# A change to a kernel

A Trainium2 kernel in Tile for eight cores. Each change is traced through the code before it is run; then its result is given, and at the end why.

## The inputs

From the reference program:

~~~python
D_MODEL = 1024
BATCH = 1
SEQ = 256
DEPTH = 2
GRID_W = 64
HEAD_DIM = 64
ATTN_HEADS = 8
ATTN_KV_HEADS = 2
ATTN_WIDTH = ATTN_HEADS * HEAD_DIM
KV_WIDTH = ATTN_KV_HEADS * HEAD_DIM
HY_HEADS = 4
HY_WIDTH = HY_HEADS * HEAD_DIM
HY_ORDER = 2
FN_GROUPS = 4
FN_WIDTH = FN_GROUPS * HEAD_DIM
D_MIX = ATTN_WIDTH + HY_WIDTH + FN_WIDTH
HY_PROJ = (HY_ORDER + 1) * HY_WIDTH
IN_COLS = ATTN_WIDTH + 2 * KV_WIDTH + HY_PROJ + FN_WIDTH
Q_BLOCK = 128
ROPE_THETA = 10000.0
SHORT_CONV = 3
HY_BANDS = 8
HY_POS_FEATS = 1 + 2 * HY_BANDS
HY_FILTER_WIDTH = 64
HY_FILTERS = HY_ORDER * 2 * HY_WIDTH
HY_FAST_DECAY_PCT = 0.3
HY_SLOW_DECAY_PCT = 1.5
HY_DECAY_TARGET = 1e-2
PEER_KEYS = 128
PEER_EXPERTS = PEER_KEYS * PEER_KEYS
PEER_HEADS = 8
PEER_DK = 256
PEER_TOPK = 16
PEER_TOKEN_BLOCK = 128
EPS = 1e-6
kernel_name = 'hybrid_attn_hyena_fnet_peer_encoder'
~~~

The reference program's inputs, by name, type and shape, before any split over the cores:

~~~text
x: bfloat16 [1, 256, 1024]
norm1_g: bfloat16 [2, 1024]
w_in: bfloat16 [2, 1024, 1792]
q_norm_g: bfloat16 [2, 64]
k_norm_g: bfloat16 [2, 64]
hy_conv_w: bfloat16 [2, 3, 768]
hy_conv_b: bfloat16 [2, 768]
hy_w1: bfloat16 [2, 17, 64]
hy_b1: bfloat16 [2, 64]
hy_freq1: bfloat16 [2, 64]
hy_w2: bfloat16 [2, 64, 64]
hy_b2: bfloat16 [2, 64]
hy_freq2: bfloat16 [2, 64]
hy_w3: bfloat16 [2, 64, 1024]
hy_bias: bfloat16 [2, 2, 256]
fn_w: bfloat16 [2, 4, 64, 64]
fn_b: bfloat16 [2, 256]
mix_norm_g: bfloat16 [2, 1024]
w_out: bfloat16 [2, 1024, 1024]
norm2_g: bfloat16 [2, 1024]
peer_w_query: bfloat16 [2, 1024, 2048]
peer_sub_keys: bfloat16 [2, 2, 8, 128, 128]
peer_u: bfloat16 [2, 16384, 1024]
peer_v: bfloat16 [2, 16384, 1024]
final_g: bfloat16 [1024]
~~~

## The kernel

This version passes the check below. Parts that the changes do not touch are left out, as marked.

~~~python
import math
import numpy as np
import ml_dtypes
import concourse.bass as bass
from concourse import mybir
from concourse.kernels.custom_comms.mesh import tile_mesh_allgather_device, tile_mesh_alltoall_device
BF = mybir.dt.bfloat16
F32 = mybir.dt.float32
U16 = mybir.dt.uint16
OP = mybir.AluOpType
AF = mybir.ActivationFunctionType
AX = mybir.AxisListType
G8 = [list(range(8))]
EPS = 1e-6
ALL = ("core_a", "core_b", "hbm")
def input_shard_spec():
    return {
        "peer_u": (None, ALL, None),
        "peer_v": (None, ALL, None),
        "w_out": (None, None, ALL),
        "peer_w_query": (None, None, ALL),
        "peer_sub_keys": (None, None, ALL, None, None),
        "fn_w": (None, ("core_a", "core_b"), None, "hbm"),
        "fn_b": (None, ALL),
        "hy_bias": (None, None, ALL),
    }
def consts():
# ... lines 28 to 45 left out
    iota = np.tile(np.arange(128)[None], (128, 1))
    gi = np.zeros((128, 4)); gi[:64, 0] = 1 / 512; gi[:64, 1] = 1 / 512; gi[64:96, 2] = 1 / 256; gi[96:, 3] = 1 / 256
    on = np.ones((128, 128))
# ... lines 49 to 52 left out
    col = np.tile(np.arange(64), 4).astype(np.float64)
# ... lines 54 to 67 left out
def kernel(tc, ins, outs):
    nc = tc.nc
    C = {k: nc.inline_tensor(v, name="cst_" + k) for k, v in consts().items()}
    pid = nc.sync.partition_id()
    pools = []
    def pool(name, bufs=1, **kw):
        p = tc.tile_pool(name=name, bufs=bufs, **kw)
        pools.append(p)
        return p.__enter__()
# ... lines 77 to 81 left out
    ps = pool("ps", space=bass.MemoryType.PSUM)
    cnt = [0]
    def acc(shape, dt=F32):
        cnt[0] += 1
        return ps.tile(shape, dt, tag="acc", bufs=4, name=f"acc{cnt[0]}")
    def trp(shape, dt=BF, tag="tr"):
        cnt[0] += 1
        return ps.tile(shape, dt, tag=tag, bufs=2, name=f"{tag}{cnt[0]}")
    def st(shape, dt, tag, bufs=1, p=None):
        cnt[0] += 1
        return (p or sp).tile(shape, dt, tag=tag, bufs=bufs, name=f"{tag}_{cnt[0]}")
    V, S, T, GP = nc.vector, nc.scalar, nc.tensor, nc.gpsimd
# ... lines 94 to 96 left out
    SLOW = dict(allow_slow_non_contiguous=True)
    W = [dict() for _ in range(2)]
# ... lines 99 to 104 left out
    mats = cp.tile([128, 900], BF, name="mats")
# ... lines 106 to 109 left out
    w1f = cp.tile([17, 2, 64], F32, name="w1f")
    w1 = cp.tile([17, 2, 64], BF, name="w1")
    dma2(out=w1[:], in_=ins["hy_w1"].rearrange("l k c -> k l c"))
    zt = cp.tile([17, 256], F32, name="zt")
    dma2(out=zt[:], in_=C["z"][:, :])
    bb = cp.tile([128, 4], BF, name="bb")
    for i, n in enumerate(("hy_b1", "hy_freq1", "hy_b2", "hy_freq2")):
        dma3(out=bb[:, i:i + 1], in_=ins[n].rearrange("l k -> (l k)").unsqueeze(1), **SLOW)
    w2 = cp.tile([128, 64], BF, name="w2")
    dma3(out=w2[:], in_=ins["hy_w2"].rearrange("l k c -> (l k) c"))
    w2f = cp.tile([128, 128], F32, name="w2f")
    GP.memset(w2f[:], 0.0)
    def wp_win(l):
        W[l]["win"] = wp.tile([128, 8, 352], BF, name=f"win{l}")
        return W[l]["win"]
    def load_win(l, q1, p1, q2, p2):
        w = W[l]
        wi = ins["w_in"][l].rearrange("(k p) c -> p k c", p=128)
        win = w.get("win") or wp_win(l)
        q1(out=win[:, :, 0:64], in_=wi[:, :, bass.ds(p1 * 64, 64)])
        q2(out=win[:, :, 64:128], in_=wi[:, :, bass.ds(512 + (p2 // 4) * 64, 64)])
        q1(out=win[:, :, 128:192], in_=wi[:, :, bass.ds(640 + (p1 // 4) * 64, 64)])
        for j in range(3):
            q, pp = ((q2, p2), (q1, p1), (q2, p2))[j]
            q(out=win[:, :, 192 + 32 * j:224 + 32 * j], in_=wi[:, :, bass.ds(768 + 256 * j + pp * 32, 32)])
        q1(out=win[:, :, 288:352], in_=wi[:, :, bass.ds(1536 + (p1 // 2) * 64, 64)])
    load_win(0, dma, pid, dma, pid)
    qkg = cp.tile([128, 2, 2, 64], BF, name="qkg")
    dma(out=qkg[:, :, 0], in_=ins["q_norm_g"][:, :].partition_broadcast(128))
    dma(out=qkg[:, :, 1], in_=ins["k_norm_g"][:, :].partition_broadcast(128))
    ropet = cp.tile([128, 256], F32, name="ropet")
    dma(out=ropet[:], in_=C["rope"][:, :])
    decay = cp.tile([128, 2, 32], F32, name="decay")
    dma(out=decay[:], in_=C["decay"][:, :, bass.ds(pid * 32, 32)])
    w3 = cp.tile([128, 4, 32], BF, name="w3")
    dma(out=w3[:], in_=ins["hy_w3"].rearrange("l k (o c) -> (l k) o c", o=4)[:, :, bass.ds(pid * 32, 32)])
    hb = cp.tile([128, 2, 64], BF, name="hb")
    dma(out=hb[:], in_=ins["hy_bias"].rearrange("l o c -> l (o c)").partition_broadcast(128))
    cw = cp.tile([128, 2, 3, 3, 32], BF, name="cw")
# ... lines 149 to 151 left out
    NU = 5
    OB = 2
    def load_u0(k):
        u = st([128, 2, 1024], BF, "u", NU, up)
        dma(out=u[:], in_=ins["peer_u"][0, 256 * k:256 * k + 256].rearrange("(i p) d -> p i d", p=128))
        W[0].setdefault("u", []).append(u)
    load_u0(0)
    dft = cp.tile([128, 3, 2, 2, 256], BF, name="dft")
    dma(out=dft[:].rearrange("p a b c f -> p (a b c f)"), in_=C["dft"][:, :])
    FW, IV, FL = dft[:, 0], dft[:, 1], dft[:, 2]
    load_u0(1)
    xo = cp.tile([128, 2, 128], BF, name="xo")
    dma(out=xo[:], in_=x_in[:, bass.ds(pid * 128, 128)].rearrange("(t p) d -> p t d", p=128))
    cb = cp.tile([1, 2, 3, 32], BF, name="cb")
    dma(out=cb[:], in_=ins["hy_conv_b"].rearrange("l (a c) -> l a c", a=3)[:, :, bass.ds(pid * 32, 32)].unsqueeze(0))
    dd = cp.tile([64, 128], BF, name="dd")
    dma3(out=dd[:], in_=C["dd"][:, :])
    fnw = cp.tile([64, 2, 32], BF, name="fnw")
    dma3(out=fnw[:], in_=ins["fn_w"].rearrange("l o k c -> k (l o) c"))
    colb = cp.tile([128, 4], BF, name="colb")
# ... lines 172 to 177 left out
    col = cp.tile([128, 4], F32, name="col")
    grow = cp.tile([128, 4, 128], BF, name="grow")
# ... lines 180 to 182 left out
    sel = cp.tile([128, 16], BF, name="sel")
    dma(out=sel[:], in_=C["mats"][:, bass.ds(pid * 16, 16)])
    def load_mid(l):
        w = W[l]
        wo = ins["w_out"][l]
        w["wout"] = wt = wp.tile([128, 8, 128], BF, name=f"wout{l}")
        dma(out=wt[0:64], in_=wo[0:512].rearrange("(s p) c -> p s c", p=64))
        dma(out=wt[64:96], in_=wo[512:768].rearrange("(s p) c -> p s c", p=32))
        dma(out=wt[96:128], in_=wo[768:1024].rearrange("(s p) c -> p s c", p=32))
        w["wq"] = wq = st([128, 8, 256], BF, "wq")
        dma(out=wq[:], in_=ins["peer_w_query"][l].rearrange("(k p) c -> p k c", p=128))
        w["keys"] = kt = wp.tile([128, 2, 128], BF, name=f"keys{l}")
        dma(out=kt[:], in_=ins["peer_sub_keys"][l, :, 0].rearrange("a k d -> k a d"))
    turn = [0]
    class Exchange:
        def __init__(self, *outs):
            turn[0] ^= 1
            self.cm = tc.collective(replica_groups=G8, shared_outs=list(outs), sems=len(outs), stream="ab"[turn[0]])
            self.cc = self.cm.__enter__()
            self.sems = list(self.cc.sems)
            self.left = len(outs)
        def send(self, out, src, wait=True, **kw):
            sem = self.sems.pop(0)
            self.cc.remote_dma_broadcast_einops(out, src, remote_sem=sem, **kw)
            w = lambda: self.cc.wait_inc(sem, 16, acquire=[out])
            return w() if wait else w
        def gather(self, out, src, pat="R p f -> S p R f", wait=True):
            return self.send(out, src, wait, repeat=pat)
        def swap(self, out, src):
            self.send(out, src, rearrange="R P S F -> S P R F")
        def close(self):
            self.cm.__exit__(None, None, None)
    def hold(dst, src):
        GP.tensor_copy(dst, src)
    def load_u(l, ks, after=None):
        W[l].setdefault("u", [])
        for k in ks:
            u = st([128, 2, 1024], BF, "u", NU, up)
            if after is not None:
                hold(u[0:1, 0, 0:1], after)
            dma(out=u[:], in_=ins["peer_u"][l, 256 * k:256 * k + 256].rearrange("(i p) d -> p i d", p=128))
            W[l]["u"].append(u)
    def load_v(l, ks, after=None):
        W[l].setdefault("v", [])
        for k in ks:
            v = st([128, 4, 1024], BF, "v", 4, vp)
            if after is not None:
                hold(v[0:1, 0, 0:1], after)
            dma(out=v[:], in_=ins["peer_v"][l, 512 * k:512 * k + 512].rearrange("(i p) d -> p i d", p=128))
            W[l]["v"].append(v)
    nhalf = cp.tile([128, 16], F32, name="nhalf")
    GP.memset(nhalf[:], -0.5)
    def rsq(dst, src, n):
        GP.tensor_tensor(dst, src, nhalf[:, 0:n], OP.pow)
    def prep_small():
        tcs = cp.tile([128, 2, 2, 4, 64], F32, name="tcs")
        g4 = qkg[:].rearrange("p l q d -> p (l q) d")
        sw = qkg[:].rearrange("p l q (a h i) -> p (l q) a h i", a=2, h=2)
        for t in range(2):
            co = ropet[:, 64 * t:64 * t + 64]
            si = ropet[:, 128 + 64 * t:128 + 64 * t + 64]
            GP.tensor_tensor(tcs[:, t, 0], g4, co.unsqueeze(1).to_broadcast([128, 4, 64]), OP.mult)
            so = tcs[:, t, 1].rearrange("p q (a h i) -> p q a h i", a=2, h=2)
            sv = si.rearrange("p (a h i) -> p a h i", a=2, h=2)
            for h in range(2):
                GP.tensor_tensor(so[:, :, :, h], sw[:, :, :, 1 - h], sv[:, :, h].unsqueeze(1).to_broadcast([128, 4, 2, 16]), OP.mult)
        return tcs
    def prep_cd():
        a = trp([64, 2, 2, 32], F32, "uu")
        for l in range(2):
            for i in range(2):
                T.matmul(a[:, l, i], dd[:, 64 * i:64 * i + 64], fnw[:, l], start=True, stop=True)
        cdw = cp.tile([64, 2, 64], BF, name="cdw")
        V.tensor_copy(cdw[:], a[:].rearrange("p l a c -> p l (a c)"))
        return cdw
    spec = {}
    def prep_filter():
        GP.tensor_copy(w1f[:], w1[:])
        for l in range(2):
            GP.tensor_copy(w2f[64 * l:64 * l + 64, 64 * l:64 * l + 64], w2[64 * l:64 * l + 64, :])
        bbf = st([128, 4], F32, "bbf")
        GP.tensor_copy(bbf[:], bb[:])
        GP.tensor_scalar(bbf[:, 1:2], bbf[:, 1:2], 0.5 / math.pi, None, OP.mult)
        GP.tensor_scalar(bbf[:, 3:4], bbf[:, 3:4], 0.5 / math.pi, None, OP.mult)
        def sine(out, pre, b, f):
            u = st([128, 256], F32, "hs", 2)
            V.tensor_scalar(u[:], pre, bbf[:, b:b + 1], bbf[:, f:f + 1], OP.add, OP.mult)
            k = st([128, 256], F32, "hs", 2)
            V.tensor_scalar(k[:], u[:], 12582912.0, 12582912.0, OP.add, OP.subtract)
            V.tensor_tensor(u[:], u[:], k[:], OP.subtract)
            S.activation(out, u[:], AF.Sin, scale=6.283185)
# ... lines 274 to 278 left out
        h2 = st([128, 256], BF, "h2")
        a = trp([128, 256], F32, "uu"); T.matmul(a[:], w2f[:], h1[:], start=True, stop=True)
        yield
        sine(h2[:], a[:], 2, 3)
        yield
        h3 = st([128, 2, 2, 2, 2, 32], F32, "sco")
        a3 = [trp([128, 2, 4, 32], F32, "uu") for _ in range(2)]
        for t in range(2):
            for l in range(2):
                T.matmul(a3[l][:, t].rearrange("p o c -> p (o c)"), h2[64 * l:64 * l + 64, 128 * t:128 * t + 128],
                         w3[64 * l:64 * l + 64].rearrange("k o c -> k (o c)"), start=True, stop=True)
        for t in range(2):
            for l in range(2):
                V.tensor_tensor(h3[:, t, l].rearrange("p a b c -> p (a b) c"), a3[l][:, t],
                                decay[:, t].unsqueeze(1).to_broadcast([128, 4, 32]), OP.mult)
        sq = st([128, 2, 256], BF, "rk")
        S.activation(sq[:], h3[:].rearrange("p t l a b c -> p t (l a b c)"), AF.Square)
        GP.memset(h3[0:1, 0, :, :, 1], 0.0)
        pd = st([128, 2, 2, 4, 32], BF, "qs", 2)
        yield
        for t in range(2):
            h = h3[:, t].rearrange("p l a b c -> p (l a) b c")
            GP.tensor_tensor(pd[:, t, 0], h[:, :, 0], h[:, :, 1], OP.add)
            GP.tensor_tensor(pd[:, t, 1], h[:, :, 0], h[:, :, 1], OP.subtract)
        sqd = st([128, 2, 4, 32], BF, "sqd")
        s5 = sq[:].rearrange("p t (a b c) -> p t a b c", b=2, c=32)
        for t in range(2):
            V.tensor_tensor(sqd[:, t], s5[:, t, :, 0], s5[:, t, :, 1], OP.add)
        a = trp([128, 1], F32, "uu")
        for t in range(2):
            T.matmul(a[:], sqd[:, t].rearrange("p a c -> p (a c)"), ones[:, 0:1], start=t == 0, stop=t == 1)
        n2 = st([128, 1], F32, "n2")
        V.tensor_scalar(n2[:], a[:], EPS, None, OP.add)
        r1 = st([128, 1], F32, "r1")
        rsq(r1[:], n2[:], 1)
        a = trp([128, 2, 2, 128], F32, "uu")
        for fc in range(2):
            for cs in range(2):
                for t in range(2):
                    T.matmul(a[:, fc, cs], FW[:, t, cs, 128 * fc:128 * fc + 128],
                             pd[:, t, cs].rearrange("p o c -> p (o c)"), start=t == 0, stop=t == 1)
        yield
        kk = cp.tile([128, 2, 2, 2, 2, 32], F32, name="kk")
        nk = cp.tile([128, 2, 2, 2, 2, 32], F32, name="nk")
        eye32 = st([128, 128], F32, "eye32")
        GP.tensor_copy(eye32[:], ident)
        rnb = st([128, 128], F32, "rnb")
        V.tensor_copy(rnb[:], r1[:].to_broadcast([128, 128]))
        b = trp([128, 128], F32, "uu")
        T.matmul(b[:], rnb[:], eye32[:], start=True, stop=True)
        rn = st([128, 128], F32, "rn")
        S.copy(rn[:], b[:])
        k4 = kk[:].rearrange("p f s l o c -> p (f s) (l o c)")
        V.tensor_tensor(k4, a[:].rearrange("p f s c -> p (f s) c"), rn[:].unsqueeze(1).to_broadcast([128, 4, 128]), OP.mult)
        kf = kk[:].rearrange("p f s l o c -> p f s (l o c)")
        nf = nk[:].rearrange("p f s l o c -> p f s (l o c)")
        V.tensor_tensor(kf[:, :, 0], kf[:, :, 0], hb[:].rearrange("p l c -> p (l c)").unsqueeze(1).to_broadcast([128, 2, 128]), OP.add)
        S.copy(nf[:, :, 0], kf[:, :, 1])
        V.tensor_scalar(nf[:, :, 1], kf[:, :, 1], -1.0, None, OP.mult)
        spec.update(kk=kk, nk=nk)
        yield
    bg = [iter(())]
    cd = []
    def step():
        next(bg[0], None)
    def prep_k(l):
        kT = st([128, 2, 128], BF, "kT")
        tr = trp([128, 2, 128])
        for p in range(2):
            T.transpose(tr[:, p], W[l]["keys"][:, p], ident)
        S.copy(kT[:], tr[:])
        W[l]["kT"] = kT
    def prep_u(l):
# ... lines 352 to 354 left out
        for c in range(8):
            ut = st([128, 8, 2, 128], BF, f"ut{c}", 1, up)
            w["ut"].append(ut)
            u = w["u"][c]
            for k4 in range(2):
                deep = fst["deep"]
                tr = trp([128, 4, 2, 128], BF) if deep == "tr" else acc([128, 4, 2, 128], BF) if deep and n % 2 else trp([128, 4, 2, 128], BF, "uu")
                for kk in range(4):
                    k = 4 * k4 + kk
                    for i in range(2):
                        T.transpose(tr[:, kk, i], u[:, i, 128 * k:128 * k + 128], ident)
                (V.tensor_copy if n % 2 and not act_only[0] else S.copy)(ut[:, 4 * k4:4 * k4 + 4], tr[:])
                n += 1
                yield n
    filler = [iter(())]
    act_only = [False]
    fst = dict(n=0, deep=False)
    def fill(n, deep=False):
        for _ in range(n):
            fst["deep"] = deep
            if next(filler[0], None) is not None:
                fst["n"] += 1
    def need(n):
        fill(max(0, n - fst["n"]))
    def warm(n, tag="uu"):
        a = trp([128, 512], F32, tag)
        for _ in range(n):
            T.matmul(a[:], ident, dft[:, 0].rearrange("p a b f -> p (a b f)")[:, 0:512], start=True, stop=True)
    def xtile():
        t32 = st([128, 8, 65], F32, "xT", 2)
        return t32, t32[:].bitcast(BF)
    def first_x():
        junk = st([128, 1024], BF, "oj", OB)
        ss, xT = [], []
        xg = st([128, 2, 1024], BF, "mg")
        for t in range(2):
# ... lines 391 to 405 left out
        return xT, [xo[:, 0], xo[:, 1]], ss
    def rms_of(ss, eng=None):
        s = st([128, 1], F32, "ms", 2)
        (eng or V).tensor_scalar(s[:], ss, 1.0 / 1024, EPS, OP.mult, OP.add)
        r = st([128, 1], F32, "r", 2)
        rsq(r[:], s[:], 1)
        return s, r
    def got_rms(x):
        ss = st([128, 1], F32, "ss", 2)
        V.reduce_sum(ss[:], x[:, :, 128:130].bitcast(F32).rearrange("p r s -> p s r"), axis=AX.X)
        return ss
    class Send:
        def __init__(self, g, rows=False):
            self.g, self.rows = g, rows
            self.o32, self.yg = {}, {}
        def put(self, t, y):
            o = self.o32[t] = st([128, 65], F32, "ob", 2)
            b = o[:].bitcast(BF)[:, 0:128]
            if not self.rows:
                self.yg[t] = st([128, 128], BF, "yg", 2)
                b = self.yg[t][:]
            V.tensor_tensor(b, y, self.g, OP.mult)
            junk = st([128, 128], BF, "sqj")
            S.activation(junk[:], y, AF.Square, accum_out=o[:, 64:65])
        def go(self, t, ex, x):
            if not self.rows:
                tr = trp([128, 128])
                T.transpose(tr[:], self.yg[t][:], ident)
                V.tensor_copy(self.o32[t][:].bitcast(BF)[:, 0:128], tr[:])
            ex.gather(x[0][:], self.o32[t][:])
            return x[1]
    def mixer(l, xT, own, ss):
# ... lines 438 to 453 left out
        def proj_f():
            for t in range(2):
                for k in range(8):
                    T.matmul(pf[:, 128 * t:128 * t + 128], win[:, k, 288:352], xT[t][:, k, 0:128], start=k == 0, stop=k == 7)
# ... lines 458 to 461 left out
        for t in range(2):
# ... lines 463 to 470 left out
            V.reduce_sum(s4[:], sq[:], axis=AX.X)
            V.scalar_tensor_tensor(s4[:], s4[:], 1.0 / 64, e2[t][:].to_broadcast([128, 2]), OP.mult, OP.add)
            r4 = st([128, 2], F32, "r4", 2)
            rsq(r4[:], s4[:], 2)
# ... lines 475 to 477 left out
            for h in range(2):
                V.tensor_tensor(mh[:, :, h], qh[:, :, 1 - h], ts[:, :, h], OP.mult)
            V.tensor_tensor(m1[:], m1[:], m2[:], OP.add)
            if l == 0:
                if t:
                    act_only[0] = True
                    fill(2, "tr")
                    act_only[0] = False
                step()
                if t == 0:
                    proj_f()
                    cd.append(prep_cd())
            def norm(t=t, m1=m1, r4=r4):
                b = st([128, 2, 64], BF, "rq", 2)
                V.tensor_tensor(b[:], m1[:], r4[:].unsqueeze(2).to_broadcast([128, 2, 64]), OP.mult)
                rq.append(b)
            norms.append(norm)
        for t in range(2):
            norms[t]()
        for t in range(2):
            u = st([128, 3, 96], BF, "uw", 2)
            V.scalar_tensor_tensor(u[:], pa[t][:, 192:288].unsqueeze(1).to_broadcast([128, 3, 96]), r[t][:],
                                   cw[:, l].rearrange("p j a c -> p j (a c)"), OP.mult, OP.mult)
            uw.append(u)
        pfs = st([64, 256], BF, "pfs")
        S.copy(pfs[:], pf[:])
        mix = st([128, 256], BF, "mix")
        sqm = st([128, 256], BF, "sqm")
        if l:
            act_only[0] = True
            fill(1)
            act_only[0] = False
        tr = trp([64, 2, 256])
        for t in range(2):
            for a in range(2):
                T.transpose(tr[:, a, 128 * t:128 * t + 128], rq[t][:, a], ident)
        qkT = st([64, 2, 256], BF, "qkT")
        S.copy(qkT[:], tr[:])
        if l == 0:
            step()
        else:
            warm(1)
        sc = acc([128, 2, 256])
        for t in range(2):
            T.matmul(sc[:, t], qkT[:, 0, 128 * t:128 * t + 128], qkT[:, 1], start=True, stop=True)
        y = acc([128, 2, 96])
        for t in range(2):
            ops = [(sh0, uw[t][:, 0]), (ident, uw[t][:, 1]), (sh2, uw[t][:, 2]),
                   (ed0, uw[0][:, 0]) if t else (ed2, uw[1][:, 2]),
                   (ones[0:1, :], cb[:, l].rearrange("o a c -> o (a c)"))]
            for i, (a, b) in enumerate(ops):
                T.matmul(y[:, t], a, b, start=i == 0, stop=i == 4)
        hv = st([128, 2, 96], BF, "hv")
        S.copy(hv[:], y[:])
        def hy_spec(zin, o):
            uf = acc([128, 2, 2, 32])
            for cs in range(2):
                for fc in range(2):
                    for t in range(2):
                        T.matmul(uf[:, cs, fc], FW[:, t, cs, 128 * fc:128 * fc + 128], zin[:, t], start=t == 0, stop=t == 1)
            p1 = st([128, 2, 2, 32], BF, "p1")
            p2 = st([128, 2, 2, 32], BF, "p2")
            V.tensor_tensor(p1[:], uf[:], kk[:, :, 0, l, o].unsqueeze(1).to_broadcast([128, 2, 2, 32]), OP.mult)
            V.tensor_tensor(p2[:], uf[:], nk[:, :, :, l, o].rearrange("p f s c -> p s f c"), OP.mult)
            return p1, p2
        fv = trp([128, 2, 64], F32)
        for t in range(2):
            T.matmul(fv[:, t], pfs[:, 128 * t:128 * t + 128], cd[0][:, l], start=True, stop=True)
        fvs = st([128, 2, 64], BF, "fvs")
        for t in range(2):
# ... lines 548 to 550 left out
        z = st([128, 2], F32, "z")
        V.reduce_max(mx[:], sc[:], axis=AX.X)
        V.tensor_scalar(mx[:], mx[:], -0.125, None, OP.mult)
        for t in range(2):
            S.activation(pe[t][:], sc[:, t], AF.Exp, bias=mx[:, t:t + 1], scale=0.125, accum_out=z[:, t:t + 1])
        kk, nk = spec["kk"], spec["nk"]
        p1, p2 = hy_spec(hv[:, :, 0:32], 0)
        tr = trp([32, 256])
        for t in range(2):
            T.transpose(tr[:, 128 * t:128 * t + 128], hv[:, t, 64:96], ident)
        x2T = st([96, 256], BF, "x2T")
        x2g = st([96, 256], BF, "x2g")
        S.copy(x2T[64:96], tr[:])
        fo = trp([128, 256], F32, "uu")
        n = 0
        for t in range(2):
            for cs in range(2):
                T.matmul(fo[96:128], fvs[:, t, 32 * cs:32 * cs + 32], FL[:, t, cs], start=n == 0, stop=n == 3, tile_position=(0, 96))
                n += 1
        yo = acc([128, 2, 32])
        for t in range(2):
            n = 0
            for fc in range(2):
                for cs in range(2):
                    for src in (p1[:, cs, fc], p2[:, 1 - cs, fc]):
                        T.matmul(yo[:, t], IV[:, fc, cs, 128 * t:128 * t + 128], src, start=n == 0, stop=n == 7)
                        n += 1
        z1 = st([128, 2, 32], BF, "z1")
        V.tensor_tensor(z1[:], yo[:], hv[:, :, 32:64], OP.mult)
        warm(1)
        V.reciprocal(z[:], z[:])
        for t in range(2):
            V.tensor_scalar(pe[t][:], pe[t][:], z[:, t:t + 1], None, OP.mult)
        p1, p2 = hy_spec(z1[:], 1)
        warm(1)
        pT = []
        for t in range(2):
            tr = trp([128, 2, 128])
            for k in range(2):
                T.transpose(tr[:, k], pe[t][:, 128 * k:128 * k + 128], ident)
            b = st([128, 2, 128], BF, "pT", 2)
            S.copy(b[:], tr[:])
            pT.append(b)
        yo = acc([128, 256])
        n = 0
        for fc in range(2):
            for cs in range(2):
                for src in (p1[:, cs, fc], p2[:, 1 - cs, fc]):
                    T.matmul(yo[64:96], src, IV[:, fc, cs], start=n == 0, stop=n == 7, tile_position=(0, 64))
                    n += 1
        ao = acc([64, 2, 128])
        for t in range(2):
            for k in range(2):
                T.matmul(ao[:, t], vv[:, k], pT[t][:, k], start=k == 0, stop=k == 1)
        if l == 0:
            V.tensor_copy(col[:], colb[:])
        V.tensor_scalar(x2g[64:96], x2T[64:96], col[64:96, l:l + 1], None, OP.mult)
        V.tensor_scalar(mix[96:128], fo[96:128], col[96:128, 2 + l:3 + l], col[96:128, l:l + 1], OP.add, OP.mult)
        S.activation(sqm[96:128], fo[96:128], AF.Square, bias=col[96:128, 2 + l:3 + l])
        S.activation(mix[0:64], ao[:].rearrange("p t c -> p (t c)"), AF.Copy, scale=col[0:64, l:l + 1])
        S.activation(sqm[0:64], ao[:].rearrange("p t c -> p (t c)"), AF.Square)
        V.tensor_tensor(mix[64:96], yo[64:96], x2g[64:96], OP.mult)
        mu = st([96, 256], F32, "hs", 2)
        V.tensor_tensor(mu[64:96], yo[64:96], x2T[64:96], OP.mult)
        S.activation(sqm[64:96], mu[64:96], AF.Square)
        warm(2)
        a = acc([128, 2, 4])
        for t in range(2):
            T.matmul(a[:, t], sqm[:, 128 * t:128 * t + 128], gind, start=True, stop=True)
        gs = st([128, 8], F32, "gs")
        V.tensor_copy(gs[:], a[:].rearrange("p t g -> p (t g)"))
        mg = st([128, 8, 256], BF, "mg")
        gsr = st([128, 8, 8], F32, "gsr")
        x1 = [xtile() for _ in range(2)]
        ex = Exchange(mg[:], gsr[:], x1[0][0][:], x1[1][0][:])
        w0 = ex.gather(mg[:], mix[:], wait=False)
        w1 = ex.gather(gsr[:], gs[:], wait=False)
        w0()
        w1()
        if l == 0:
            V.tensor_copy(iox[:], iota.unsqueeze(2).to_broadcast([128, 128, 8]))
        prep_k(l)
        act_only[0] = True
        fill(3, True)
        loads(l, 0, mg[0:1, 0, 0:1])
        s8 = st([128, 8], F32, "s8")
        V.reduce_sum(s8[:], gsr[:].rearrange("p r s -> p s r"), axis=AX.X)
        rb, Rt, ms, y1 = [], [], [], []
        for t in range(2):
            b = st([128, 4], F32, "r8", 2)
            V.tensor_scalar(b[:], s8[:, 4 * t:4 * t + 4], EPS, None, OP.add)
            rsq(b[:], b[:], 4)
            rb.append(b)
        out = Send(grow[:, l])
        def rows_r(t):
            b = st([128, 4, 32], BF, "rb", 2)
            V.tensor_copy(b[:], rb[t][:].unsqueeze(2).to_broadcast([128, 4, 32]))
            a = trp([128, 128], F32)
            T.matmul(a[:], b[:].rearrange("p g c -> p (g c)"), ident, start=True, stop=True)
            b = st([128, 128], BF, "Rt", 2)
            S.copy(b[:], a[:])
            Rt.append(b)
        def scale(t):
            m = st([128, 8, 128], BF, "oj", OB)
            V.tensor_tensor(m[:], mg[:, :, 128 * t:128 * t + 128], Rt[t][:].unsqueeze(1).to_broadcast([128, 8, 128]), OP.mult)
            ms.append(m)
        def w_out(t):
            a = acc([128, 128])
            for k in range(8):
                T.matmul(a[:], ms[t][:, k], w["wout"][:, k], start=k == 0, stop=k == 7)
            y1.append(a)
        def resid(t):
            b = st([128, 128], F32, "own", 4)
            V.tensor_tensor(b[:], y1[t][:], own[t], OP.add)
            y1[t] = b
        x1T = []
# ... lines 667 to 685 left out
    def peer(l, xT, own):
        w = W[l]
        sc, hT, r, aq, qs, Rs = [], [], [], [], [], []
# ... lines 689 to 693 left out
        def query(t):
            _, q = rms_of(got_rms(xT[t])[:])
            r.append(q)
            a = acc([128, 2, 128])
            for p in range(2):
                for k in range(8):
                    T.matmul(a[:, p], w["wq"][:, k, 128 * p:128 * p + 128], xT[t][:, k, 0:128], start=k == 0, stop=k == 7)
            b = st([128, 2, 2, 128], BF, "qs", 2)
            S.copy(b[:, 0], a[:])
            qs.append(b)
            aq.append(a)
        def row(t):
            rbb = st([128, 128], BF, "rbb", 2)
            GP.tensor_copy(rbb[:], r[t][:].to_broadcast([128, 128]))
            a = trp([128, 128], F32)
            T.matmul(a[:], rbb[:], ident, start=True, stop=True)
            b = st([128, 128], BF, "R", 2)
            S.copy(b[:], a[:])
            Rs.append(b)
        def low(t):
            V.tensor_tensor(qs[t][:, 1], aq[t][:], qs[t][:, 0], OP.subtract)
        def scores(t):
            a = acc([128, 2, 128])
            for p in range(2):
                for h in range(2):
                    T.matmul(a[:, p], qs[t][:, h, p], w["kT"][:, p], start=h == 0, stop=h == 1)
            sc.append(a)
        def scaled(t, eng):
            b = st([128, 8, 128], BF, "hTt", 2)
            eng.tensor_tensor(b[:], xT[t][:, :, 0:128], Rs[t][:].unsqueeze(1).to_broadcast([128, 8, 128]), OP.mult)
            hT.append(b)
        act_only[0] = True
        query(0)
        query(1)
# ... lines 728 to 732 left out
        for p in range(2):
            V.max(v16[:, 0, p, 0:8], sc[0][:, p])
        row(1)
        scaled(0, V)
        scaled(1, GP)
        gas = [[st([128, 4, 128], BF, f"ga{t}{i4}") for i4 in range(4)] for t in range(2)]
        half = {}
        def pre(t, i4, part=None):
            need(4 * i4 + 4)
            a = half[0] if part == 1 else acc([128, 4, 128])
            half[0] = a
            for ii in (range(4) if part is None else range(2 * part, 2 * part + 2)):
                for k in range(8):
                    T.matmul(a[:, ii], w["ut"][2 * i4 + ii // 2][:, k, ii % 2], hT[t][:, k], start=k == 0, stop=k == 7)
            if part != 0:
                S.activation(gas[t][i4][:], a[:], AF.Gelu)
        for i4 in range(3):
            pre(0, i4)
        tp = [(t, p) for t in range(2) for p in range(2)]
        for t in range(2):
            if t:
                for p in range(2):
                    V.max(v16[:, t, p, 0:8], sc[t][:, p])
            for p in range(2):
                V.match_replace(s2[:, t, p], v16[:, t, p, 0:8], sc[t][:, p], -3e38)
            for p in range(2):
                V.max(v16[:, t, p, 8:16], s2[:, t, p])
            for p in range(2):
                V.max_index(i16[:, t, p, 0:8], v16[:, t, p, 0:8], sc[t][:, p])
        cd = st([128, 2, 88], F32, "cand")
        for a0, na, nb, o in ((0, 2, 16, 0), (2, 6, 8, 32), (8, 8, 1, 80)):
            V.tensor_tensor(cd[:, :, o:o + na * nb].rearrange("p t (a b) -> p t a b", a=na),
                            v16[:, :, 0, a0:a0 + na].unsqueeze(3).to_broadcast([128, 2, na, nb]),
                            v16[:, :, 1, 0:nb].unsqueeze(2).to_broadcast([128, 2, na, nb]), OP.add)
        for t, p in tp[0:1]:
            V.max_index(i16[:, t, p, 8:16], v16[:, t, p, 8:16], s2[:, t, p])
# ... lines 769 to 781 left out
        ge = st([128, 2, 16], F32, "ge")
        gz = st([128, 2], F32, "gz")
        q2, sh, a1, b1, o2 = [st([128, 2, 16], U16, n) for n in ("q2", "sh", "a1", "b1", "o2")]
        abf = st([128, 2, 2, 16], BF, "abf")
        V.tensor_tensor(ge[:], bv[:], bv[:, :, 0:1].to_broadcast([128, 2, 16]), OP.subtract)
        for t in range(2):
            V.max_index(bp[:, t, 8:16], bv[:, t, 8:16], cd[:, t])
        for t in range(2):
            V.tensor_tensor(ge[:, t], ge[:, t], r[t][:].to_broadcast([128, 16]), OP.mult)
        S.activation(ge[:], ge[:], AF.Tanh, scale=0.5)
        gd = st([128, 2, 16], F32, "gd")
        GP.tensor_scalar(gd[:], ge[:], -1.0, 1.0, OP.mult, OP.add)
        pre(0, 3)
        pre(1, 0)
        pre(1, 1, 0)
        V.tensor_scalar(q2[:], bp[:], 80, 3, OP.is_lt, OP.mult)
        V.tensor_scalar(o2[:], bp[:], 80, 35, OP.is_ge, OP.mult)
        V.scalar_tensor_tensor(sh[:], bp[:], 32.0, q2[:], OP.is_lt, OP.add)
        V.scalar_tensor_tensor(o2[:], bp[:], 32.0, o2[:], OP.is_ge, OP.add)
        V.tensor_tensor(a1[:], bp[:], sh[:], OP.logical_shift_right)
        for t, p in tp[3:4]:
            V.max_index(i16[:, t, p, 8:16], v16[:, t, p, 8:16], s2[:, t, p])
        V.tensor_tensor(b1[:], a1[:], sh[:], OP.logical_shift_left)
        V.scalar_tensor_tensor(abf[:, :, 0], o2[:], -2.0, a1[:], OP.mult, OP.add)
        V.tensor_tensor(abf[:, :, 1], bp[:], b1[:], OP.subtract)
        i16f = st([128, 4, 16], BF, "i16f")
        V.tensor_copy(i16f[:], i16[:].rearrange("p t a k -> p (t a) k"))
        eq = st([128, 64, 16], BF, "eq")
        V.tensor_tensor(eq[:], iota[:, 0:16].unsqueeze(1).to_broadcast([128, 64, 16]),
                        abf[:].rearrange("p t a k -> p (t a k)").unsqueeze(2).to_broadcast([128, 64, 16]), OP.is_equal)
        eq4 = eq[:].rearrange("p (g k) a -> p g k a", g=4)
        V.tensor_tensor(eq4, eq4, i16f[:].unsqueeze(2).to_broadcast([128, 4, 16, 16]), OP.mult)
        V.reciprocal(gd[:], gd[:])
        V.scalar_tensor_tensor(ge[:], ge[:], 1.0, gd[:], OP.add, OP.mult)
        for n in (8, 4, 2):
            V.tensor_tensor(eq[:, :, 0:n], eq[:, :, 0:n], eq[:, :, n:2 * n], OP.add)
        e2v = eq[:].rearrange("p (t g) a -> p t g a", t=2)
        V.tensor_tensor(pk[:, :, 0:2].rearrange("p t a k -> p t (a k)"), e2v[:, :, :, 0], e2v[:, :, :, 1], OP.add)
        V.reduce_sum(gz[:], ge[:], axis=AX.X)
        V.reciprocal(gz[:], gz[:])
        V.tensor_tensor(pk[:, :, 2], ge[:], gz[:].unsqueeze(2).to_broadcast([128, 2, 16]), OP.mult)
        rk = st([128, 6, 8, 16], BF, "rk")
        gts = [st([128, 8, 16, 16], BF, "gt", 2) for _ in range(2)]
        ex = Exchange(rk[:], *[g[:].rearrange("p s i t -> p s (i t)") for g in gts])
        ex.gather(rk[:], pk[:].rearrange("p t q k -> p (t q) k"), "R p q k -> S p q R k")
        loads(l, 2, rk[0:1, 0, 0, 0:1])
        a = acc([128, 3, 32])
        for q in range(3):
            for t in range(2):
                T.matmul(a[:, q, 16 * t:16 * t + 16], rk[:, 3 * t + q].rearrange("p r k -> p (r k)"), sel[:], start=True, stop=True)
        ijg = st([128, 3, 32], BF, "ijg")
        V.tensor_copy(ijg[:], a[:])
        act_only[0] = False
        pre(1, 1, 1)
        pre(1, 2, 0)
        stgs = [st([128, 128, 16], BF, "stg", 2) for _ in range(2)]
        oi, oj = {}, {}
        bc = lambda q, c: ijg[:, q, 8 * c:8 * c + 8].unsqueeze(1).to_broadcast([128, 128, 8])
        def hot_i(c, eng):
            oi[c] = st([128, 128, 8], BF, "oi", OB)
            V.tensor_tensor(oi[c][:], iox[:], bc(0, c), OP.is_equal)
            eng.tensor_tensor(oi[c][:], oi[c][:], bc(2, c), OP.mult)
        def hot_j(c):
            oj[c] = st([128, 128, 8], BF, "oj", OB)
            V.tensor_tensor(oj[c][:], iox[:], bc(1, c), OP.is_equal)
        def gates(c):
            for b in range(2):
                a = trp([128, 4, 128], F32, ("tr", "uu")[b])
                for q in range(4):
                    T.matmul(a[:, q], oj[c][:, :, 4 * b + q], oi[c][:, :, 4 * b + q], start=True, stop=True)
                o = 8 * (c % 2) + 4 * b
                (V.tensor_copy if b and c < 2 else S.copy)(stgs[c // 2][:, :, o:o + 4].rearrange("p e t -> p t e"), a[:])
        def swap(h):
            ex.swap(gts[h][:].rearrange("p s i t -> p s (i t)"), stgs[h][:].rearrange("p (s i) t -> p s (i t)", s=8))
        def weigh(h, i4):
            v = gas[h][i4][:].rearrange("p i (s t) -> p i s t", s=8)
            V.tensor_tensor(v, v, gts[h][:, :, 4 * i4:4 * i4 + 4].rearrange("p s i t -> p i s t"), OP.mult)
        hot_i(1, GP)
        hot_i(0, V)
        hot_j(0)
        hot_j(1)
        pre(1, 2, 1)
        gates(0)
        gates(1)
        swap(0)
        hot_i(3, GP)
        hot_i(2, V)
        hot_j(2)
        hot_j(3)
        pre(1, 3)
        S.activation(dume[:], gas[1][3][0:1, 3, 0:1], AF.Exp)
        gates(2)
        gates(3)
        swap(1)
        ex.close()
        weigh(0, 0)
        weigh(0, 1)
        vb = [acc([128, 512]) for _ in range(4)]
        def vmm(h, d, i):
            T.matmul(vb[2 * h + d][:], gas[h][i // 4][:, i % 4], w["v"][i // 4][:, i % 4, 512 * d:512 * d + 512],
                     start=i == 0, stop=i == 15)
        for i in range(4):
# ... lines 884 to 888 left out
        for i in range(4, 16):
            for d in range(2):
                vmm(0, d, i)
        for i4 in range(4):
            weigh(1, i4)
        osts = [st([128, 8, 128], BF, "oj", OB) for _ in range(2)]
        for d in range(2):
            (V.tensor_copy if d else S.copy)(osts[0][:, 4 * d:4 * d + 4], vb[d][:].rearrange("p (s d) -> p s d", s=4))
        orc = [st([128, 8, 128], BF, "oi", OB) for _ in range(2)]
        xs = [xtile() for _ in range(2)]
# ... lines 899 to 904 left out
        for d in range(2):
            for i in range(12, 16):
                vmm(1, d, i)
            src = vb[2 + d][:].rearrange("p (s d) -> p s d", s=4)
            S.copy(osts[1][:, 4 * d:4 * d + 2], src[:, 0:2])
            V.tensor_copy(osts[1][:, 4 * d + 2:4 * d + 4], src[:, 2:4])
        ex.swap(orc[1][:], osts[1][:])
        y2 = []
        out = Send(grow[:, 2]) if l == 0 else Send(grow[:, 3], True)
        for t in range(2):
            a = acc([128, 128])
            for k in range(8):
                T.matmul(a[:], ident, orc[t][:, k], start=k == 0, stop=k == 7)
            b = st([128, 128], F32, "own", 4)
            V.tensor_tensor(b[:], a[:], own[t], OP.add)
            y2.append(b[:])
            out.put(t, b[:])
# ... lines 922 to 924 left out
            if l == 0:
                if t == 0:
                    filler[0] = prep_u(1)
                    fst["n"] = 0
                    fill(3, True)
            else:
                warm(1)
        return y2, xs
    def loads(l, at, g):
        if l == 0:
            if at == 0:
                load_u(0, range(5, 7), g)
            elif at == 1:
                load_u(0, range(7, 8), g)
                load_v(0, range(2), g)
            elif at == 2:
                load_v(0, range(2, 4), g)
            elif at == 4:
                hold(wp_win(1)[0:1, 0, 0:1], g)
                load_win(1, dma, pid, dma, pid)
                load_mid(1)
                load_u(1, range(2), g)
            elif at == 5:
                load_u(1, range(2, NU), g)
        else:
            if at == 0:
                load_v(1, range(2, 3), g)
            elif at == 1:
                load_v(1, range(3, 4), g)
    order = tc.manual_schedule(engines={T.engine, V.engine, S.engine, nc.sync.engine})
    order.__enter__()
    dume = st([1, 1], F32, "dume")
    V.memset(dume[:], 0.0)
    S.activation(dume[:], dume[:], AF.Sin)
    bg[0] = prep_filter()
    xT, own, ss = first_x()
    a = trp([128, 512], F32, "uu")
    for _ in range(3):
        T.matmul(a[:], ident, mats[:, 0:512], start=True, stop=True)
    step()
    step()
    S.activation(dume[:], dume[:], AF.Exp)
    tcs = prep_small()
    load_mid(0)
    for k in range(2, 5):
        load_u0(k)
    filler[0] = prep_u(0)
    iox = cp.tile([128, 128, 8], BF, name="iox")
    x1T, own = mixer(0, xT, own, ss)
    own, xT = peer(0, x1T, own)
    load_u(1, range(NU, 8), xT[1][0:1, 0, 0:1])
    load_v(1, range(2), xT[1][0:1, 0, 0:1])
    x1T, own = mixer(1, xT, own, None)
    _, fin = peer(1, x1T, own)
    for t in range(2):
        _, q = rms_of(got_rms(fin[t])[:])
        ot = st([128, 8, 128], BF, "hTt", 2)
        V.tensor_scalar(ot[:], fin[t][:, :, 0:128], q[:], None, OP.mult)
        (dma2 if t else dma)(out=outs[0][0, 128 * t:128 * t + 128], in_=ot[:].rearrange("p r d -> p (r d)"))
    order.__exit__(None, None, None)
    for p in reversed(pools):
        p.__exit__(None, None, None)
~~~

## The check

Each version is built for the chip and then run in the instruction-level simulator with its race detector on. The run must end, and the outputs must be finite and agree with the reference within bounds. A version can fail by a data race, a semaphore race, a deadlock, NaN or inf, wrong values, a read of memory that it has not written, or a refusal by the build. The simulator fills memory that was never written with NaN and refuses most reads of bytes that still belong to an earlier tile. Tile gives a tile its slot at its first write; tiles of one tag take their slots in the order in which the code first writes them, while other ready work may be reordered; a deadlock over slots is found when the kernel is built.

## Change 1, to the kernel above

~~~diff
--- before.py
+++ after.py
@@ -212,14 +212,14 @@
             self.send(out, src, rearrange="R P S F -> S P R F")
         def close(self):
             self.cm.__exit__(None, None, None)
-    def hold(dst, src):
-        GP.tensor_copy(dst, src)
-    def load_u(l, ks, after=None):
+    def hold(dst, src, eng=None):
+        (eng or GP).tensor_copy(dst, src)
+    def load_u(l, ks, after=None, eng=None):
         W[l].setdefault("u", [])
         for k in ks:
             u = st([128, 2, 1024], BF, "u", NU, up)
             if after is not None:
-                hold(u[0:1, 0, 0:1], after)
+                hold(u[0:1, 0, 0:1], after, eng)
             dma(out=u[:], in_=ins["peer_u"][l, 256 * k:256 * k + 256].rearrange("(i p) d -> p i d", p=128))
             W[l]["u"].append(u)
     def load_v(l, ks, after=None):
@@ -328,14 +328,17 @@
         T.matmul(b[:], rnb[:], eye32[:], start=True, stop=True)
         rn = st([128, 128], F32, "rn")
         S.copy(rn[:], b[:])
-        k4 = kk[:].rearrange("p f s l o c -> p (f s) (l o c)")
-        V.tensor_tensor(k4, a[:].rearrange("p f s c -> p (f s) c"), rn[:].unsqueeze(1).to_broadcast([128, 4, 128]), OP.mult)
-        kf = kk[:].rearrange("p f s l o c -> p f s (l o c)")
-        nf = nk[:].rearrange("p f s l o c -> p f s (l o c)")
-        V.tensor_tensor(kf[:, :, 0], kf[:, :, 0], hb[:].rearrange("p l c -> p (l c)").unsqueeze(1).to_broadcast([128, 2, 128]), OP.add)
-        S.copy(nf[:, :, 0], kf[:, :, 1])
-        V.tensor_scalar(nf[:, :, 1], kf[:, :, 1], -1.0, None, OP.mult)
-        spec.update(kk=kk, nk=nk)
+        a4 = a[:].rearrange("p f s (l c) -> p (f s) l c", l=2)
+        for l in range(2):
+            k4 = kk[:, :, :, l].rearrange("p f s o c -> p (f s) (o c)")
+            V.tensor_tensor(k4, a4[:, :, l], rn[:, 64 * l:64 * l + 64].unsqueeze(1).to_broadcast([128, 4, 64]), OP.mult)
+            kf = kk[:, :, :, l].rearrange("p f s o c -> p f s (o c)")
+            nf = nk[:, :, :, l].rearrange("p f s o c -> p f s (o c)")
+            V.tensor_tensor(kf[:, :, 0], kf[:, :, 0], hb[:, l].unsqueeze(1).to_broadcast([128, 2, 64]), OP.add)
+            S.copy(nf[:, :, 0], kf[:, :, 1])
+            V.tensor_scalar(nf[:, :, 1], kf[:, :, 1], -1.0, None, OP.mult)
+            spec.update(kk=kk, nk=nk)
+            yield
         yield
     bg = [iter(())]
     cd = []
@@ -515,11 +518,6 @@
         S.copy(qkT[:], tr[:])
         if l == 0:
             step()
-        else:
-            warm(1)
-        sc = acc([128, 2, 256])
-        for t in range(2):
-            T.matmul(sc[:, t], qkT[:, 0, 128 * t:128 * t + 128], qkT[:, 1], start=True, stop=True)
         y = acc([128, 2, 96])
         for t in range(2):
             ops = [(sh0, uw[t][:, 0]), (ident, uw[t][:, 1]), (sh2, uw[t][:, 2]),
@@ -527,6 +525,9 @@
                    (ones[0:1, :], cb[:, l].rearrange("o a c -> o (a c)"))]
             for i, (a, b) in enumerate(ops):
                 T.matmul(y[:, t], a, b, start=i == 0, stop=i == 4)
+        sc = acc([128, 2, 256])
+        for t in range(2):
+            T.matmul(sc[:, t], qkT[:, 0, 128 * t:128 * t + 128], qkT[:, 1], start=True, stop=True)
         hv = st([128, 2, 96], BF, "hv")
         S.copy(hv[:], y[:])
         def hy_spec(zin, o):
@@ -577,12 +578,12 @@
                         n += 1
         z1 = st([128, 2, 32], BF, "z1")
         V.tensor_tensor(z1[:], yo[:], hv[:, :, 32:64], OP.mult)
-        warm(1)
+        warm(1, "tr")
         V.reciprocal(z[:], z[:])
         for t in range(2):
             V.tensor_scalar(pe[t][:], pe[t][:], z[:, t:t + 1], None, OP.mult)
         p1, p2 = hy_spec(z1[:], 1)
-        warm(1)
+        warm(1, "tr")
         pT = []
         for t in range(2):
             tr = trp([128, 2, 128])
@@ -604,6 +605,7 @@
                 T.matmul(ao[:, t], vv[:, k], pT[t][:, k], start=k == 0, stop=k == 1)
         if l == 0:
             V.tensor_copy(col[:], colb[:])
+            step()
         V.tensor_scalar(x2g[64:96], x2T[64:96], col[64:96, l:l + 1], None, OP.mult)
         V.tensor_scalar(mix[96:128], fo[96:128], col[96:128, 2 + l:3 + l], col[96:128, l:l + 1], OP.add, OP.mult)
         S.activation(sqm[96:128], fo[96:128], AF.Square, bias=col[96:128, 2 + l:3 + l])
@@ -746,8 +748,12 @@
                     T.matmul(a[:, ii], w["ut"][2 * i4 + ii // 2][:, k, ii % 2], hT[t][:, k], start=k == 0, stop=k == 7)
             if part != 0:
                 S.activation(gas[t][i4][:], a[:], AF.Gelu)
-        for i4 in range(3):
-            pre(0, i4)
+        pre(0, 0)
+        fill(1)
+        for t, i4 in ((0, 1), (1, 0)):
+            for part in range(2):
+                pre(t, i4, part)
+                fill(1)
         tp = [(t, p) for t in range(2) for p in range(2)]
         for t in range(2):
             if t:
@@ -791,9 +797,12 @@
         S.activation(ge[:], ge[:], AF.Tanh, scale=0.5)
         gd = st([128, 2, 16], F32, "gd")
         GP.tensor_scalar(gd[:], ge[:], -1.0, 1.0, OP.mult, OP.add)
+        for part in range(2):
+            pre(1, 1, part)
+            fill(2)
+        pre(0, 2)
         pre(0, 3)
-        pre(1, 0)
-        pre(1, 1, 0)
+        pre(1, 2, 0)
         V.tensor_scalar(q2[:], bp[:], 80, 3, OP.is_lt, OP.mult)
         V.tensor_scalar(o2[:], bp[:], 80, 35, OP.is_ge, OP.mult)
         V.scalar_tensor_tensor(sh[:], bp[:], 32.0, q2[:], OP.is_lt, OP.add)
@@ -832,8 +841,7 @@
         ijg = st([128, 3, 32], BF, "ijg")
         V.tensor_copy(ijg[:], a[:])
         act_only[0] = False
-        pre(1, 1, 1)
-        pre(1, 2, 0)
+        pre(1, 2, 1)
         stgs = [st([128, 128, 16], BF, "stg", 2) for _ in range(2)]
         oi, oj = {}, {}
         bc = lambda q, c: ijg[:, q, 8 * c:8 * c + 8].unsqueeze(1).to_broadcast([128, 128, 8])
@@ -860,7 +868,7 @@
         hot_i(0, V)
         hot_j(0)
         hot_j(1)
-        pre(1, 2, 1)
+        pre(1, 3, 0)
         gates(0)
         gates(1)
         swap(0)
@@ -868,7 +876,7 @@
         hot_i(2, V)
         hot_j(2)
         hot_j(3)
-        pre(1, 3)
+        pre(1, 3, 1)
         S.activation(dume[:], gas[1][3][0:1, 3, 0:1], AF.Exp)
         gates(2)
         gates(3)
@@ -945,12 +953,12 @@
                 load_mid(1)
                 load_u(1, range(2), g)
             elif at == 5:
-                load_u(1, range(2, NU), g)
+                load_u(1, range(2, 4), g, V)
         else:
             if at == 0:
-                load_v(1, range(2, 3), g)
+                load_v(1, range(1, 2), g)
             elif at == 1:
-                load_v(1, range(3, 4), g)
+                load_v(1, range(2, 4), g)
     order = tc.manual_schedule(engines={T.engine, V.engine, S.engine, nc.sync.engine})
     order.__enter__()
     dume = st([1, 1], F32, "dume")
@@ -972,8 +980,8 @@
     iox = cp.tile([128, 128, 8], BF, name="iox")
     x1T, own = mixer(0, xT, own, ss)
     own, xT = peer(0, x1T, own)
-    load_u(1, range(NU, 8), xT[1][0:1, 0, 0:1])
-    load_v(1, range(2), xT[1][0:1, 0, 0:1])
+    load_u(1, range(4, 8), xT[1][0:1, 0, 0:1])
+    load_v(1, range(1), xT[1][0:1, 0, 0:1])
     x1T, own = mixer(1, xT, own, None)
     _, fin = peer(1, x1T, own)
     for t in range(2):
~~~

### Trace

1. Hunks in order.
 - `hold`/`load_u` gain `eng`: the first write of a "u" tile may be on `V`.
 - `prep_filter`: `kk`/`nk` are built per layer, with a `yield` inside the loop. PSUM `a` (tag "uu") is read in two trips.
 - mixer: `y` is written before `sc` (tag "acc", 4 slots), and layer 1's `warm(1)` is gone.
 - Two `warm` calls move to tag "tr". A sixth `step()` follows `V.tensor_copy(col[:], colb[:])`.
 - peer: `pre` calls are reordered and split, with `fill` between them ("acc", "uu", `half`, `ut`).
 - `loads`: `u(1,2..3)` on `V` at 5; `v(1,1)` at 0; `v(1,2..3)` at 1. After peer 0: `u(1,4..7)` and `v(1,0)`.

2. `hold(u[0:1, 0, 0:1], after, eng)`. Can the `V` copy block the ordered `V` queue for ever? Tag "u" has 5 slots. Counted on, u(0,0..7) take slots 0 1 2 3 4 0 1 2, and u(1,0..4) take 3 4 0 1 2. u(1,2) follows u(0,5), and u(1,3) follows u(0,6). Those are last read by `prep_u(0)`, which has run out before `pre(0, 3)`, far earlier on `T`. The call sites for `at` 4 and 5 are in lines left out, but branch 4 writes u(1,0..1) by GP and carries indices 0 and 1, so it has to be traced first. Operands are one SBUF element each, and `g` is produced by earlier code. The copy followed by the DMA on the same bytes is a write-write pair that Tile tracks. No cycle appears in what is printed.

3. Per-layer filter: are the views right? `kk` is [128,f2,s2,l2,o2,c32] with strides f=256, s=128, l=64, o=32. `kk[:, :, :, l]` merges (f s) at step 128 with 4 entries and (o c) as 64 contiguous, giving [128,4,64]. `a4[:, :, l]` is [128,4,64] and `rn[:, 64*l:64*l+64]` broadcasts to the same. Column order of `a` comes from `pd[:, t, cs]`, "p (l a) ..", so it is l, then o, then c, and the split by l is the right one. `hb[:, l]` is [128,64], broadcast to [128,2,64], against `kf[:, :, 0]` of [128,2,64]. Only `a` is in PSUM, so the rule on one PSUM tensor input for VectorE (the Trainium skill, PSUM page) holds.

4. Are enough steps taken? Visible yields before the change: after the h2 matmul, after the second `sine`, after `pd`, after the transform into `a`, and the last. Visible steps: two at the top, two in the t loop, one after `qkT`, which is five. Lines 274 to 278 are left out. The passing code reads `spec["kk"]` in mixer 0 after the fifth step, so that step had at least reached `spec.update`. Now the same step ends at the l=0 `yield` with `spec` set, and the sixth step does l=1. Mixer 0 reads `kk[:, :, 0, l, o]` and `nk[..., l, o]` with l=0 only, written by the fifth step. Mixer 1 reads l=1, written by the sixth. No unwritten read.

5. `a` now lives in "uu" from step four to step six. Does anything in between need both slots? Step five writes `b`, in the other slot, released by `S.copy(rn[:], b[:])`. Then `fo = trp([128, 256], F32, "uu")` needs one: Tile allocates from a free pool, so it can have `b`'s. The two `warm` calls that would have wanted a third now use "tr", and the removed `warm(1)` was layer 1 only. `sc`, `y`, `uf`, `yo` and `ao` are "acc". The next "uu" is `warm(2)`, after the sixth step: `a` is released there by the l=1 `tensor_tensor`, and `fo` by the reads just after it. If slots were strictly rotated, `fo` would wait on `a`, whose last reader comes later: `V` reaches it only past `mix`-side work that needs `T` beyond `fo`. The free-pool rule closes this, and it remains the most delicate spot.

6. Sixth step's neighbours. `V`: `col` copy, l=1 multiply, add, negate, then `x2g`. `S`: `nf` copy between the `pT` copies and the `sqm` square. Both depend only on `a` and `rn`, finished earlier. No wait runs backwards.

7. "tr" with `warm`: [128,512] F32 is 2 KiB, one bank, equal to the [128,4,2,128] BF tile already in the tag. Earlier "tr" tiles `fv` and the `hv` transpose have their readers traced before (`fvs`'s lines are left out; `fvs` is read by `fo` before the first `warm`). The warm tile has no reader, so its matmul's end releases it.

8. `y` before `sc`. `y` needs `uw`, produced on `V` earlier. `sc` needs `qkT`. Slots: the pair serves two new tiles either way, and their predecessors' readers (`uw` for `pa`, `pfs` for `pf`) are all traced ahead. `sc` is read by `reduce_max` and the Exp activations before `uf` and `yo` matter. Four slots suffice: y, sc, uf, yo.

9. `pre` and `half`. Sequence: (0,0); (0,1,0) sets `half`, fill, (0,1,1) uses it; (1,0,0)/(1,0,1) likewise; (1,1,0), fill(2), (1,1,1); (0,2); (0,3); (1,2,0), then `a = acc([128, 3, 32])`, which does not touch `half`; (1,2,1); (1,3,0), gates, (1,3,1). Every part 1 meets its own part 0. All eight (t,i4) pairs appear once; `gas[0][*]` precede `weigh(0, ..)` and `gas[1][3]` precedes the `dume` Exp.

10. Accumulation across parts: each `a[:, ii]` group runs k=0..7 to its stop before the next start. A later start clears the bits of the bank, not the data (PSUM page), so the first half survives the fills and gates between.

11. "acc" slots: `sc[0]` and `sc[1]` are live through the first loop, leaving two. (0,0) and (0,1) take them, and (1,0) waits for Gelu (0,0), ahead on `S`. Fills use "uu" with `deep` False and `S` copies since `act_only[0]` is True. (1,0) needs `hT[1]` from GP: `Rs[1]` comes from `row(1)`, earlier on `T`. At the end (1,2,0) plus [128,3,32] is two slots, then (1,3,0) one, and all are free for `vb`.

12. Fill counts: `need(8)`, then single fills, then `fill(2)` twice. u(0,7) is wanted from the fifteenth fill. Its load is at 1, whose call line is left out; nothing printed shows the fills reaching fifteen ahead of it. An exhausted generator returns None and adds nothing. In layer 1 all eight u are appended before mixer 1, and `fill(3, True)` in peer 0 touches u(1,0..1) only, loaded at 4.

13. After peer 0: u(1,5..7) reuse the slots of u(1,0..2) at the same place as before. u(1,4) follows u(0,7), already read. GP is outside `manual_schedule`, so its holds can be placed as slots free. `v` order is 0, then 1, then 2..3: list indices agree with `w["v"][i // 4]`, and layer 0's v tiles are read by `vmm` earlier. The sync queue carries one v load less before mixer 1.

14. Weighing: no fault is found in the printed lines. The riskiest new access is the l=1 read of `a` in the sixth step, with `fo` between; it is closed by `b`'s release at `S.copy(rn[:], b[:])` and by both `warm(1, "tr")`. A residual risk is a slot deadlock around "uu" or the `V` hold at hidden call sites. The forecast is that the version is expected to pass.

Verdict before the run: it passes the check (chance of passing: 84 in 100).

### Result

The version passed the check.

## Why change 1 passed

A near version deadlocked:

~~~text
concourse.bass_interp.DeadlockException: Deadlock detected!
Tile uu93_525 (needed by I-526, InstMatmult from kernel.py::385) is waiting for a slot of tag 'uu' of pool 'ps' (bufs=2); all of that tag's slots are held by uu61_410, uu90_501.
If the tiles on a line above must be live at the same time, raise bufs= for their tag or give some of them another tag.
Core 0, ins I-531, InstMatmult from kernel.py::538 deadlocked waiting for instruction I-526, InstMatmult from kernel.py::385 to start in instruction I-531
Core 0, ins I-532, InstMatmult from kernel.py::538 deadlocked waiting for instruction I-531, InstMatmult from kernel.py::538 to start in instruction I-532
[cut]
~~~

From that version to this one:

~~~diff
--- before.py
+++ after.py
@@ -579,10 +579,10 @@
         z1 = st([128, 2, 32], BF, "z1")
         V.tensor_tensor(z1[:], yo[:], hv[:, :, 32:64], OP.mult)
-        warm(1)
+        warm(1, "tr")
         V.reciprocal(z[:], z[:])
         for t in range(2):
             V.tensor_scalar(pe[t][:], pe[t][:], z[:, t:t + 1], None, OP.mult)
         p1, p2 = hy_spec(z1[:], 1)
-        warm(1)
+        warm(1, "tr")
         pT = []
         for t in range(2):
@@ -606,4 +606,5 @@
         if l == 0:
             V.tensor_copy(col[:], colb[:])
+            step()
         V.tensor_scalar(x2g[64:96], x2T[64:96], col[64:96, l:l + 1], None, OP.mult)
         V.tensor_scalar(mix[96:128], fo[96:128], col[96:128, 2 + l:3 + l], col[96:128, l:l + 1], OP.add, OP.mult)
@@ -630,5 +631,4 @@
         w1()
         if l == 0:
-            step()
             V.tensor_copy(iox[:], iota.unsqueeze(2).to_broadcast([128, 128, 8]))
         prep_k(l)
~~~

The riskiest place is tag "uu", which has two slots. `prep_filter` now yields after layer 0, so its transform result `a` stays live until the sixth `step()`, where layer 1's `V.tensor_tensor(k4, a4[:, :, l], ...)` reads it last. `b` frees its slot at `S.copy(rn[:], b[:])`, and `fo` takes it. `fo` is read only after the sixth step, by `mix[96:128]` and `sqm[96:128]`. From `fo` to that step both slots are full, so a third "uu" tile written there would have to wait for one of them, and ahead of the matmuls of the second `hy_spec` that wait could not end.

`warm(1, "tr")` avoids that wait twice. The near version had `warm(1)`, whose default tag is "uu", and its message says what follows: `uu93_525` finds both slots held by `uu61_410` and `uu90_501`. The numbers in these names come from `cnt`: after `fo`, `yo` takes 91 and `z1` takes 92, so `uu90` is `fo` and `uu93` is the first warm tile; `uu61` is the filter's `a`, the only other "uu" tile still to be read there. Counted through the listing and the diff, line 385 is the matmul in `warm` and line 538 the matmul in `hy_spec`, so I-531, a matmul of the second `hy_spec` call, waits for I-526, the warm matmul. The readers that would free the slots come later in the manual order, behind results of that `hy_spec`.

The rule is in the message (`bufs=2`, a tile waits for a slot of its tag) and in the code, which puts TensorE under `manual_schedule`. In the passing kernel the same `warm(1)` lines were safe because one step read all of `a` before `fo`.

On a chip. No chip run of this version is shown, and a pass in the simulator leaves that open.

The trace in hindsight. Step 5 decided it: it counted `a` and `fo` as the two "uu" tiles and saw that the warm calls "would have wanted a third". The near run bears this out.

Step 6 is false in "Both depend only on `a` and `rn`": the `V` add also reads `hb`, and the `S` copy reads `kf[:, :, 1]`, which the step's own multiply writes. The conclusion stands.

Steps 2 and 12 rested on unprinted `loads` call sites, and step 8 on unprinted readers of `pa`. The pass settles, for the simulator, the doubts left in step 14 about "uu" and the `V` hold. Whether `warm(1, "tr")` alone would have cured the near version was not run.

To carry over. When a generator is split by a new yield so that a PSUM tile lives into a later step, list every tile of that tag written before the tile's new last reader in the manual order and compare those that must be live at the same time with `bufs`. Warm-up matmuls count, because they take a slot too.
